# A change to a kernel

A Trainium2 kernel in Tile. Each change is traced through the code before it is run; then its result is given, and at the end why.

## The inputs

From the reference program:

~~~python
D_MODEL = 1024
BATCH = 1
SEQ = 1024
DEPTH = 1
MEM_LEN = 256
EXPAND = 2
D_MIX = EXPAND * D_MODEL
GLA_HEADS = 4
GLA_HEAD_K = 128
GLA_HEAD_V = 256
GLA_KEY_WIDTH = GLA_HEADS * GLA_HEAD_K
GLA_VAL_WIDTH = GLA_HEADS * GLA_HEAD_V
GLA_LOWRANK = 16
GLA_GATE_TAU = 16.0
HGRN_HEADS = 4
HGRN_HEAD_DIM = 128
HGRN_WIDTH = HGRN_HEADS * HGRN_HEAD_DIM
LB_FLOOR = 1e-30
XATTN_HEADS = 4
XATTN_HEAD_DIM = 128
XATTN_WIDTH = XATTN_HEADS * XATTN_HEAD_DIM
SPLIT_SIZES = (GLA_KEY_WIDTH, GLA_KEY_WIDTH, GLA_VAL_WIDTH, GLA_LOWRANK,
               HGRN_WIDTH, HGRN_WIDTH, HGRN_WIDTH,
               XATTN_WIDTH,
               D_MIX)
D_IN_PROJ = 6160
CHUNK = 16
NORM_EPS = 1e-6
PLE_DIM = 256
CHUNK_2 = 128
A_GROUPS = 8
A_GROUP_DIM = D_MODEL // A_GROUPS
A_WIDTH = A_GROUPS * A_GROUP_DIM
B_HEADS = 8
B_QK_DIM = 64
B_V_DIM = 2 * B_QK_DIM
B_QK_WIDTH = B_HEADS * 2 * B_QK_DIM
B_WIDTH = B_HEADS * B_V_DIM
Q_BLOCK = 128
ROPE_THETA = 10000.0
LN_EPS = 1e-5
RMS_EPS = 1e-5
def setup_inputs(seed=0):
    out = dict(first_inputs(seed))
    for name, value in second_inputs(seed + 1).items():
        if name != "x":
            out[name + "_2"] = value
    return out
def setup_inputs(seed=0):
    import zlib
    import numpy as np
    out = dict(_drawn_inputs(seed))
    spreads = {}
    factors = {'gla_b_gate': 3.449,
     'a_ln_g_2': 35.718,
     'a_ln_b_2': 64.0,
     'a_b_s_2': 8.0,
     'b_lam_q1_2': 3.693,
     'b_lam_k1_2': 8.0,
     'b_lam_q2_2': 64.0,
     'b_lam_k2_2': 64.0,
     'b_subln_g_2': 8.0}
    for name, (base, spread) in spreads.items():
        noise = np.random.default_rng([zlib.crc32(name.encode()), seed]).standard_normal(out[name].shape)
        drawn = base * np.exp(spread * noise) if base else spread * noise
        out[name] = __import__('jax').numpy.asarray(drawn.astype(out[name].dtype))
    for name, factor in factors.items():
        out[name] = (out[name] * factor).astype(out[name].dtype)
    return out
~~~

## The kernel

This version passes the check below. Parts that the changes do not touch are left out, as marked.

~~~python
import math
from contextlib import ExitStack, contextmanager
import numpy as np
import concourse.bass as bass
import concourse.tile as tile
from concourse import mybir
from concourse.masks import make_identity
from concourse._compat import with_exitstack
F32 = mybir.dt.float32
F32R = mybir.dt.float32r
I32 = mybir.dt.int32
U8 = mybir.dt.uint8
AF = mybir.ActivationFunctionType
ALU = mybir.AluOpType
AX = mybir.AxisListType
PSUM = bass.MemoryType.PSUM
P = 128
D = 1024
S = 1024
KT = D // P
NT = S // P
HALF = 512
EPS1 = 1e-6
ALPHA = 2.0 ** 0.25
def _fm(w, c0):
    k = w.shape[0] // P
    return w[:, c0:c0 + P].reshape(k, P, P).transpose(1, 0, 2).reshape(P, k * P)
def _tm(w, c0, half):
    x = w[half * 512:(half + 1) * 512, c0:c0 + 256]
    return x.reshape(4, P, 256).transpose(1, 0, 2).reshape(P, 1024)
def _rm(w, k):
    return w[k * P:(k + 1) * P, :]
GQ, GK, GV, GLR, HQ, HF, HI, XQ, GATE = 0, 512, 1024, 2048, 2064, 2576, 3088, 3600, 4112
UNITS = [("x", h) for h in range(4)] + [("g", h) for h in range(4)] + [("h", h) for h in range(4)]
# ... lines 35 to 40 left out
    def proj(u):
        kind, h = u
        if kind == "x":
            return [_fm(w_in, XQ + h * P)]
        if kind == "g":
            return [_fm(w_in, GQ + h * P), _fm(w_in, GK + h * P),
                    _tm(w_in, GV + h * 256, 0), _tm(w_in, GV + h * 256, 1)]
        r = [_fm(w_in, HF + h * P), _fm(w_in, HQ + h * P)]
        if h % 2 == 0:
            r += [_tm(w_in, HI + h * P, 0), _tm(w_in, HI + h * P, 1)]
        return r
    def mixed(u):
        kind, h = u
        return {"x": (1536 + h * P, 1), "g": (h * 256, 2), "h": (1024 + h * P, 1)}[kind]
    def gates(u):
        c0, n = mixed(u)
        return [_fm(w_in, GATE + c0 + f * P) for f in range(n)]
    def wout(u):
        c0, n = mixed(u)
        return [_rm(w_out, c0 // P + f) for f in range(n)]
# ... lines 61 to 73 left out
def level_masks():
    j = np.arange(P)[:, None]
    m = np.zeros((P, 8, 64), bool)
    for l in range(7):
        half = 1 << l
        i = np.arange(64)
        pos = (i // half) * 2 * half + half + i % half
        m[:, l] = ((j // (2 * half)) == (pos // (2 * half))[None]) & ((j % (2 * half)) < half)
        if l == 0:
            m[:, 0] |= (j == pos[None])
    m[:, 7] = j == (2 * np.arange(64))[None]
    return m.reshape(P, 512).astype(np.float32)
def columns(v):
    return np.ascontiguousarray(np.asarray(v).reshape(-1, P).T)
class Ctx:
    pass
def mm3(nc, ps, terms):
    n, done = len(terms), []
    for i, (lh, ll, rh, rl) in enumerate(terms):
        done.append(nc.tensor.matmul(ps, lhsT=lh, rhs=rh, start=i == 0, stop=False))
        done.append(nc.tensor.matmul(ps, lhsT=lh, rhs=rl, start=False, stop=False))
        done.append(nc.tensor.matmul(ps, lhsT=ll, rhs=rh, start=False, stop=i == n - 1))
    return done
def f32(ap):
    return ap.bitcast(F32)
def split(nc, h, l, x, eng=None):
    nc.scalar.activation(h, x, AF.Copy)
    (eng or nc.gpsimd).tensor_tensor(l, x, f32(h), ALU.subtract)
def weight_piece(c, src, dst=None, eng=None):
    raw = c.raw.tile([P, 1024], F32, name="wraw", tag="wraw")
    c.nc.sync.dma_start(raw, src)
    if dst is None:
        dst = (c.wp.tile([P, 1024], F32R, name="wh", tag="wh", bufs=3), c.wp.tile([P, 1024], F32R, name="wl", tag="wl", bufs=3))
    split(c.nc, *dst, raw, eng)
    return dst
@with_exitstack
def first_block(ctx, tc, c, ins, y, q_dram):
    nc = tc.nc
    hpool = ctx.enter_context(tc.tile_pool(name="h", bufs=1))
    c.ps1 = ctx.enter_context(tc.tile_pool(name="ps1", bufs=3, space=PSUM))
    c.ps2 = ctx.enter_context(tc.tile_pool(name="ps2", bufs=3, space=PSUM))
    c.raw = ctx.enter_context(tc.tile_pool(name="raw1", bufs=2))
    c.masks = hpool.tile([P, 512], U8, name="masks")
    wp = c.wp
    wst = ins["ws1"]
    c.wi = 0
    def piece(dst=None, eng=None):
        c.wi += 1
        return weight_piece(c, wst[c.wi - 1], dst, eng)
    def fm(ps, w, xh, xl, n=KT):
        h, l = w
        mm3(nc, ps, [(h[:, k * P:(k + 1) * P], l[:, k * P:(k + 1) * P], xh[k], xl[k]) for k in range(n)])
    def tm(ps, w2, xh, xl, t):
        terms = []
        for k in range(KT):
            h, l = w2[k // 4]
            kk = k % 4
            terms.append((xh[k][:, t * P:(t + 1) * P], xl[k][:, t * P:(t + 1) * P],
                          h[:, kk * 256:(kk + 1) * 256], l[:, kk * 256:(kk + 1) * 256]))
        mm3(nc, ps, terms)
    hxH = [c.hx.tile([P, KT, HALF], F32R, name=f"hH{s}", tag=f"H{s}") for s in range(2)]
    hxL = [c.hx.tile([P, KT, HALF], F32R, name=f"hL{s}", tag=f"L{s}") for s in range(2)]
# ... lines 136 to 138 left out
    def evac_hl(dh, dl, ps, scale_ap):
        nc.scalar.activation(dh, ps, AF.Copy, scale=scale_ap)
        nc.vector.scalar_tensor_tensor(dl, ps, scale_ap, f32(dh), op0=ALU.mult, op1=ALU.subtract)
    HH = [[hH[k][s] for k in range(KT)] for s in range(2)]
    HL = [[hL[k][s] for k in range(KT)] for s in range(2)]
    cur = Ctx()
    late = []
    NTMP = 5
    def tmp(tag, n=HALF, bufs=2, dt=F32):
        return cur.pool.tile([P, n], dt, name=tag, tag=tag, bufs=bufs)
    def T(n=HALF):
        return tmp("t", HALF, NTMP)[:, :n]
    def U():
        return tmp("u", HALF, 3)
    def a_tile():
        return c.ps1.tile([P, 512], F32, name="mm", tag="a")
    def b_tile(name):
        return c.ps2.tile([P, 512], F32, name=name, tag="b")
    def project(dst_fn):
        w = piece()
        for s in range(2):
            ps = a_tile()
            fm(ps, w, HH[s], HL[s])
            dst_fn(s, ps)
    def project_tm(dst_fn):
        w2 = (piece(), piece())
        for t2 in range(4):
            ps = a_tile()
            for i in range(2):
                t = 2 * t2 + i
                s, tt = t // 4, t % 4
                tm(ps[:, i * 256:(i + 1) * 256], w2, HH[s], HL[s], tt)
            dst_fn(t2, ps)
    def soft_parts(ps, bias):
        ab = U()
        if bias is None:
            nc.scalar.activation(ab, ps, AF.Abs)
        else:
            nc.scalar.activation(ab, ps, AF.Abs, bias=bias)
        nc.scalar.activation(ab, ab, AF.Exp, scale=-1.0)
        nc.scalar.activation(ab, ab, AF.Ln, bias=1.0)
        return ab
    def gates(nf, place=0):
        gT = []
        for f in range(nf):
            g2 = [tmp(f"gt{f + place}{s}", bufs=1) for s in range(2)]
            def dst(s, ps):
                ab = soft_parts(ps, None)
                nc.vector.scalar_tensor_tensor(ab, ps, 0.0, ab, op0=ALU.min, op1=ALU.subtract)
                nc.scalar.activation(ab, ab, AF.Exp)
                nc.vector.tensor_tensor(g2[s], ps, ab, ALU.mult)
            project(dst)
            gT.append(g2)
        return gT
    def finish(un, s, ons, o_src, wcol):
        for on, (ap, r) in zip(ons, o_src):
            nc.scalar.activation(on, ap, AF.Copy, scale=r)
        def rest():
            for f, g in enumerate(un.g):
                pt = b_tile("tr")
                for ch, on in enumerate(ons):
                    nc.tensor.transpose(pt[:, ch * P:(ch + 1) * P], on[:, f * P:(f + 1) * P], c.ident)
                nc.vector.scalar_tensor_tensor(g[s], pt, c.vec[:, wcol + f:wcol + f + 1], g[s], op0=ALU.mult, op1=ALU.mult)
        late.append(rest)
# ... lines 203 to 221 left out
    def square_sums(ot, ss):
        ons = []
        for ch in range(4):
            on = tmp("on", 256, 4)[:, :ot[ch].shape[-1]]
            nc.scalar.activation(on, ot[ch], AF.Square, accum_out=ss[:, ch:ch + 1])
            ons.append(on)
        return ons
    def new_o():
        return c.ps2.tile([P, 512], F32, name="o", tag="o", bufs=2)
    def new_v():
        return [cur.pool.tile([P, 4, 256], F32, name="v", tag="v", bufs=3) for s in range(2)]
    def project_v(v):
        project_tm(lambda t2, ps: nc.scalar.activation(
            v[t2 // 2][:, 2 * (t2 % 2):2 * (t2 % 2) + 2, :], ps.rearrange("p (t e) -> p t e", t=2), AF.Copy))
    qsc = 128.0 ** -0.5
    class Xattn:
        nf = 1
        def __init__(self, h):
            self.h = h
        def proj(self):
            self.q = [tmp("q", bufs=3) for s in range(2)]
            project(lambda s, ps: nc.scalar.activation(self.q[s], ps, AF.Copy))
        def mix(self, s, hook):
# ... lines 245 to 249 left out
            for c2 in range(2):
                sc = c.ps2.tile([P, 512], F32, name="sc", tag="b")
# ... lines 252 to 265 left out
                pt = c.ps2.tile([P, 512], F32, name="tr", tag="b")
# ... lines 267 to 282 left out
    def scan_half(s, qT, kT, bT, gs, v, dv, S_sb, o_tiles, hook):
        at = AT[c.at_i % 2]
        c.at_i += 1
        at4 = at.rearrange("p (c i) -> p c i", c=4)
        def half_views(t, m):
            v5 = t.rearrange("p (n t m) -> p n t m", t=2, m=m)
            return v5[:, :, 0, :], v5[:, :, 1, :]
        def flat(ap):
            return ap.rearrange("p a b -> p (a b)")
        def prep(l):
            if l == 7:
                return kT, half_views(qT, 1)[0]
            X = T()
            if l == 1:
                Y = T()
# ... lines 298 to 369 left out
        nc.scalar.activation(kd, kd, AF.Exp, scale=gs)
# ... lines 371 to 373 left out
        nc.scalar.activation(qI, bT, AF.Exp, scale=gs)
# ... lines 375 to 378 left out
        pt = b_tile("tr")
# ... lines 380 to 397 left out
    def running(dst, src):
        for ch in range(4):
            sl = slice(ch * P, (ch + 1) * P)
            nc.vector.tensor_tensor_scan(dst[:, sl], cur.ones, src[:, sl], 0.0, ALU.mult, ALU.add)
    class Gla:
        nf = 2
        def __init__(self, h):
            self.h = h
        def proj(self):
# ... lines 407 to 414 left out
            for s in range(2):
# ... lines 416 to 418 left out
                z = U()
                nc.vector.tensor_scalar(z, ps, bias, 0.0, op0=ALU.add, op1=ALU.min)
                nc.gpsimd.tensor_tensor(z, z, ln1, ALU.subtract)
                running(self.b[s], z)
            project(lambda s, ps: nc.scalar.activation(self.q[s], ps, AF.Copy, scale=qsc))
            project(lambda s, ps: nc.vector.tensor_copy(self.k[s], ps))
            project_v(self.v)
            self.S = tmp("S", 256, 1)
        def mix(self, s, hook):
            o2 = [new_o(), new_o()]
            ot = [o2[ch // 2][:, (ch % 2) * 256:(ch % 2) * 256 + 256] for ch in range(4)]
            scan_half(s, self.q[s], self.k[s], self.b[s], 1.0 / 16.0, self.v[s], 256, self.S, ot, hook)
            ss = tmp("ssu", 4)
            ons = square_sums(ot, ss)
            r = rstd_of(cur.pool, ss, 4, 1.0 / 256, EPS1, "g")
            finish(self, s, ons, [(ot[ch], r[:, ch:ch + 1]) for ch in range(4)], c.o_gnw)
    class Hgrn:
        nf = 1
        def __init__(self, h, even=None):
            self.h, self.even = h, even
        def proj(self):
# ... lines 440 to 445 left out
            def fgate(s, ps):
                ln1 = soft_parts(ps, None)
                zp = U()
                nc.vector.scalar_tensor_tensor(zp, ps, 0.0, ln1, op0=ALU.max, op1=ALU.add)
                nc.scalar.activation(self.k[s], zp, AF.Exp, scale=-1.0, bias=b0)
                lo = ln1
                nc.vector.scalar_tensor_tensor(lo, ps, 0.0, ln1, op0=ALU.min, op1=ALU.subtract)
                hi = U()
                nc.vector.tensor_scalar(hi, lo, b0, a0, op0=ALU.add, op1=ALU.max)
                nc.vector.tensor_scalar(lo, lo, b0, a0, op0=ALU.add, op1=ALU.min)
                nc.gpsimd.tensor_tensor(lo, lo, hi, ALU.subtract)
                nc.scalar.activation(lo, lo, AF.Exp)
# ... lines 458 to 460 left out
            project(fgate)
            project(lambda s, ps: nc.scalar.activation(self.q[s], ps, AF.Copy))
            if self.even is None:
                self.v = new_v()
                project_v(self.v)
            else:
                self.v = self.even.v
            self.S = tmp("S", 256, 1)
        def mix(self, s, hook):
            o2 = new_o()
            ot = [o2[:, ch * P:(ch + 1) * P] for ch in range(4)]
            f0 = (self.h % 2) * P
            scan_half(s, self.q[s], self.k[s], self.b[s], 1.0, self.v[s][:, :, f0:f0 + P], 128, self.S, ot, hook)
            ss = tmp("ssu", 4)
            ons = square_sums(ot, ss)
            r = rstd_of(cur.pool, ss, 4, 1.0 / 128, EPS1, "g")
            finish(self, s, ons, [(ot[ch], r[:, ch:ch + 1]) for ch in range(4)], c.o_hnw)
    def lowrank():
        G = cur.G = cur.pool.tile([P, S], F32R, name="G")
        WU = cur.WU = cur.pool.tile([P, 512], F32R, name="WU")
        nc.vector.memset(f32(G), 0.0)
        nc.vector.memset(f32(WU), 0.0)
        wl = T(P)
        nc.sync.dma_start(wl, ins["w_glr"])
        wlh = tmp("t", HALF, NTMP, F32R)[:, :P]
        wll = tmp("t", HALF, NTMP, F32R)[:, :P]
        nc.vector.tensor_copy(wlh, wl)
        nc.vector.tensor_tensor(wll, wl, f32(wlh), ALU.subtract)
        wu = T()[:16]
        nc.sync.dma_start(wu, ins["w_up"])
        nc.vector.tensor_copy(WU[0:16], wu)
        nc.vector.tensor_copy(WU[32:48], wu)
# ... lines 493 to 501 left out
    def norm_rows(src, dst, name):
        ss = tmp("ssn", 2, 3)
        for i in range(2):
            nc.scalar.activation(dst[i], src[:, i * HALF:(i + 1) * HALF], AF.Square, accum_out=ss[:, i:i + 1])
        nc.vector.tensor_tensor(ss[:, 0:1], ss[:, 0:1], ss[:, 1:2], ALU.add)
        r = rstd_of(cur.pool, ss[:, 0:1], 1, 1.0 / D, EPS1, name)
        for i in range(2):
            nc.vector.tensor_scalar(dst[i], src[:, i * HALF:(i + 1) * HALF], r[:, 0:1], None, op0=ALU.mult)
    def transposed(rows, k, dh, dl, w):
        n = len(rows) * P
        ps = c.ps2.tile([P, 512], F32, name="tr", tag="b")
        for t, r in enumerate(rows):
            j = k % 4
            nc.tensor.transpose(ps[:, t * P:(t + 1) * P], r[k // 4][:, j * P:(j + 1) * P], c.ident)
        evac_hl(dh, dl, ps[:, :n], w)
    def prologue():
        mt = [cur.pool.tile([P, D], F32, name="v", tag="v", bufs=3) for t in range(2)]
        for t in range(2):
            nc.sync.dma_start(mt[t], ins["mem"][t * P:(t + 1) * P])
        for t in range(NT):
            (nc.sync if t < 2 else nc.gpsimd).dma_start(y[t], ins["x"][t * P:(t + 1) * P])
        mh = [tmp("t", HALF, NTMP, F32R) if k < NTMP else tmp("u", HALF, 3, F32R) for k in range(KT)]
        mH = [m[:, :256] for m in mh]
        mL = [m[:, 256:] for m in mh]
        rows = []
        for t in range(2):
            r = [tmp("b", bufs=3), tmp("gt0%d" % t, bufs=1)]
            norm_rows(mt[t], r, "m")
            rows.append(r)
        for k in range(KT):
            transposed(rows, k, mH[k], mL[k], c.vec[:, c.o_mnw + k:c.o_mnw + k + 1])
        c.mkT = cur.pool.tile([P, 4, 256], F32, name="v", tag="v", bufs=3)
        c.mv = cur.pool.tile([P, 2, 512], F32, name="v", tag="v", bufs=3)
        for s in range(2):
            rows = []
            for t in range(4 * s, 4 * s + 4):
                r = [tmp("q", bufs=3), tmp("k", bufs=3)] if t % 2 == 0 else [tmp("b", bufs=3), tmp("gt1%d" % (t // 2 % 2), bufs=1)]
                norm_rows(y[t], r, "x")
                rows.append(r)
            for k in range(KT):
                transposed(rows, k, hH[k][s], hL[k][s], c.vec[:, c.o_nw + k:c.o_nw + k + 1])
        for h in range(4):
            ps = a_tile()
            fm(ps[:, :256], piece(), mH, mL)
            nc.vector.tensor_copy(c.mkT[:, h], ps[:, :256])
        for g in range(2):
            w2 = (piece(), piece())
            ps = a_tile()
            for t in range(2):
                tm(ps[:, t * 256:(t + 1) * 256], w2, mH, mL, t)
            nc.vector.tensor_copy(c.mv[:, :, g * 256:(g + 1) * 256], ps.rearrange("p (t e) -> p t e", t=2))
    ug = tc.tile_pool(name="ug", bufs=1)
    cur.pool = ug.__enter__()
    nc.scalar.preload_act_table_set("natural_log_exp_and_others")
    cur.ones = cur.pool.tile([P, P], F32, name="ones")
    nc.gpsimd.memset(cur.ones, 1.0)
    AT = [cur.pool.tile([P, HALF], F32, name=f"AT{i}") for i in range(2)]
# ... lines 559 to 566 left out
    lbt = cur.pool.tile([P, 20], F32, name="lbt")
# ... lines 568 to 574 left out
    nc.vector.tensor_scalar(A0, lb, 1e-30, None, op0=ALU.max)
    nc.scalar.activation(A0, A0, AF.Ln, scale=float(2.0 ** 50))
    nc.vector.tensor_scalar(A0, A0, -50.0 * math.log(2.0), None, op0=ALU.add)
    nc.scalar.activation(B0, lb, AF.Ln, bias=1.0, scale=-1.0)
    units = []
    for kind, h in UNITS:
        units.append(Xattn(h) if kind == "x" else Gla(h) if kind == "g" else Hgrn(h, units[-1] if h % 2 else None))
    units[0].proj()
    STEP = 10000
    base = tc.cur_priority
    last = units[-1]
    for i, un in enumerate(units):
        base += STEP
        @contextmanager
        def beside(offset=STEP // 2):
            tc.cur_priority, p0 = base + offset, tc.cur_priority
            yield
            tc.cur_priority = p0
        def first():
            if late:
                late.pop()()
            with beside():
                if i:
                    outproj(units[i - 1].g)
                if un is not last:
                    un.g = gates(un.nf)
        def second():
            late.pop()()
        tc.cur_priority = base
        if un is not last:
            un.mix(0, first)
            un.mix(1, second)
            tc.cur_priority = base + STEP * 3 // 4
            units[i + 1].proj()
            if units[i + 1] is last:
                last.g = gates(last.nf, 1)
    XH = [None, None]
    XL = [None, None]
# ... lines 613 to 615 left out
    def ple_weights():
        PW = [c.hx.tile([P, 4, 1024], F32R, name="PW", tag=tag) for tag in ("H1", "L1")]
        for k in range(4):
            piece((PW[0][:, k], PW[1][:, k]), nc.vector if k == 1 else nc.gpsimd)
        return PW
    def ple_products(PW, tiles, acc):
        for t in tiles:
            js = slice(t * P, (t + 1) * P)
            qt = cur.pool.tile([P, D], F32, name="v", tag="v", bufs=3)
            for n in range(2):
                cs = slice(n * HALF, (n + 1) * HALF)
                ps = acc()
                mm3(nc, ps, [(PW[0][:, k, js], PW[1][:, k, js], PW[0][:, 2 + k, cs], PW[1][:, 2 + k, cs]) for k in range(2)])
                nc.scalar.activation(qt[:, cs], ps, AF.Copy, scale=0.5 / ALPHA)
            nc.sync.dma_start(q_dram[js], qt)
    def final_norm(t):
        ss = tmp("ssf", 2)
        yh = [y[t][:, i * HALF:(i + 1) * HALF] for i in range(2)]
        for i in range(2):
            nc.scalar.activation(tmp("q", bufs=3), yh[i], AF.Square, accum_out=ss[:, i:i + 1])
        nc.vector.tensor_tensor(ss[:, 0:1], ss[:, 0:1], ss[:, 1:2], ALU.add)
        r = rstd_of(cur.pool, ss[:, 0:1], 1, 1.0 / D, EPS1, "f")
        for i in range(2):
            nc.vector.scalar_tensor_tensor(yh[i], yh[i], r[:, 0:1], fw[i], op0=ALU.mult, op1=ALU.mult)
    def x1_half(s):
        for t in range(4 * s, 4 * s + 4):
            final_norm(t)
        XH[s] = c.hx.tile([P, KT, HALF], F32R, name=f"XH{s}", tag=f"H{s}")
        XL[s] = c.hx.tile([P, KT, HALF], F32R, name=f"XL{s}", tag=f"L{s}")
        for t in range(4 * s, 4 * s + 4):
            j = (t % 4) * P
            for kk in range(2):
                ps = a_tile()
                for i in range(4):
                    k = 4 * kk + i
                    nc.tensor.transpose(ps[:, i * P:(i + 1) * P], y[t][:, k * P:(k + 1) * P], c.ident)
                dh = XH[s][:, 4 * kk:4 * kk + 4, j:j + P]
                dl = XL[s][:, 4 * kk:4 * kk + 4, j:j + P]
# ... lines 654 to 656 left out
    def ple_gate(g, t2, w2):
        s = t2 // 2
        ps = a_tile()
        for i in range(2):
            tm(ps[:, i * 256:(i + 1) * 256], w2, [XH[s][:, k] for k in range(KT)], [XL[s][:, k] for k in range(KT)], 2 * (t2 % 2) + i)
        cs = slice(256 * g, 256 * (g + 1))
        sg = U()
        def rest(src):
            q = T()
            nc.scalar.dma_start(q.rearrange("p (t e) -> p t e", t=2),
                                q_dram[2 * t2 * P:(2 * t2 + 2) * P, cs].rearrange("(t p) e -> p t e", p=P))
            nc.scalar.activation(sg, src, AF.Tanh, scale=0.5)
            nc.vector.scalar_tensor_tensor(sg, sg, 1.0, q, op0=ALU.add, op1=ALU.mult)
            for i in range(2):
                yc = y[2 * t2 + i][:, cs]
                nc.vector.tensor_tensor(yc, yc, sg[:, i * 256:(i + 1) * 256], ALU.add)
        if g or s:
            rest(ps)
            return None
        nc.scalar.activation(sg, ps, AF.Copy)
        return lambda: rest(sg)
    early = []
    wg = []
    NP = 4
    def first():
        late.pop()()
        with beside():
            outproj(units[-2].g)
            wg.append(ple_weights())
            ple_products(wg[0], range(NP), a_tile)
    def second():
        late.pop()()
        with beside():
            wg.extend(outproj(last.g, (0,)))
            x1_half(0)
            w0 = (piece(), piece())
            early.extend(ple_gate(0, t2, w0) for t2 in range(2))
            wg.append(w0)
    tc.cur_priority = base
    last.mix(0, first)
    last.mix(1, second)
    with beside(STEP // 2 + 500):
        ple_products(wg[0], range(NP, NT), new_o)
    late.pop()()
    outproj(last.g, (1,), wg[1:2])
    x1_half(1)
    for e in early:
        e()
    for g in range(4):
        w2 = (piece(), piece()) if g else wg[2]
        for t2 in range(0 if g else 2, 4):
            ple_gate(g, t2, w2)
    for t in range(NT):
        nc.sync.dma_start(c.z_dram[t * P:(t + 1) * P], y[t])
    ug.__exit__(None, None, None)
    return XH, XL
BF16 = mybir.dt.bfloat16
EPS2 = 1e-5
LAM0 = 0.8 - 0.6 * math.exp(-0.3 * 0)
UA, VA, ZA, QH, KH, VH, ZB, GA, GB = (1024 * i for i in range(9))
def ahead(first, second, n=8):
    first(0)
    for i in range(n):
        if i + 1 < n:
            first(i + 1)
        second(i)
def order_b(gate, product):
    for e in range(8):
        product(e)
        if 2 <= e < 6:
            gate(e + 2)
def beside(h):
    if h < 0:
        return [("v", 0), ("k", 0), ("q", 0)]
    if h == 6:
        return [("z", 6), ("k", 7), ("q", 7), ("g", 0)]
    if h == 7:
        return [("z", 7), ("g", 1), ("g", 2), ("g", 3)]
    return [("k", h + 1), ("v", h + 1), ("q", h + 1)] if h % 2 else [("z", h), ("k", h + 1), ("z", h + 1), ("q", h + 1)]
def pace(tc, h, steps, dense):
    if not steps:
        return
    order = [0]
    for b in range(7):
        order += [2 * b + 2, 2 * b + 1]
    order.append(15)
    n = len(dense)
    info = mybir.DependencyInfo(mybir.DependencyClass.NoSync, mybir.DependencyReason.DATA)
    last = -1
    for j, m in enumerate(dense):
        k = PACE(h, j, n) if PACE else -1
        if k > last and k < 16:
            tc.add_manual_dep(m.ins, steps[order[k]].ins.name, info, reason="pace")
            last = k
def PACE(h, j, n):
    return min(15, int(19 * j / n) - 1) if h == 7 else int(16 * j / n) - 1 if h == 6 else -1
def stream2(w_in, w_a, w_b, w_out):
    out = []
    def tm(w, c0):
        out.extend([_tm(w, c0, 0), _tm(w, c0, 1)])
    def fm(w, c0):
        return lambda i: out.append(_fm(w, c0 + i * P))
    for h0 in range(-1, 8):
        for what, h in beside(h0):
            if what == "v":
                tm(w_in, VH + h * P)
            else:
                out.append(_fm(w_in, {"k": KH, "q": QH, "z": ZB, "g": GB}[what] + h * P))
    order_b(fm(w_in, GB), fm(w_b, 0))
    for g in range(4):
        tm(w_in, VA + 256 * g)
    ahead(fm(w_in, UA), fm(w_in, ZA))
    ahead(fm(w_in, GA), fm(w_a, 0))
    for n in range(2):
        for k2 in range(4):
            x = w_out[k2 * 256:(k2 + 1) * 256, n * HALF:(n + 1) * HALF]
            out.append(x.reshape(2, P, HALF).transpose(1, 0, 2).reshape(P, 1024))
    return np.stack(out)
def second_block(tc, c, ins, y, XH, XL, out):
    nc = tc.nc
    c.log = []
    wst = ins["ws2"]
    wi = [0]
    stack = ExitStack()
    def pool(name, **kw):
        return tc.tile_pool(name=name, bufs=1, reuse_waits="tile", **kw)
    ps1 = stack.enter_context(pool("psa", space=PSUM))
    def pt(tag, bufs, n=HALF):
        return ps1.tile([P, n], F32, name=tag, tag=tag, bufs=bufs)
    def acc():
        return pt("a", 2)
    def tr():
        return pt("b", 1)
    def piece(dst=None):
        wi[0] += 1
        return weight_piece(c, wst[wi[0] - 1], dst)
    def fm(ps, w, xh, xl):
        h, l = w
        c.log += mm3(nc, ps, [(h[:, k * P:(k + 1) * P], l[:, k * P:(k + 1) * P], xh[k], xl[k]) for k in range(KT)])
    def tm(ps, w2, xh, xl):
        c.log += mm3(nc, ps, [(xh[k], xl[k], w2[k // 4][0][:, (k % 4) * 256:(k % 4 + 1) * 256],
                      w2[k // 4][1][:, (k % 4) * 256:(k % 4 + 1) * 256]) for k in range(KT)])
    def big(name, tag, shape=(KT, HALF)):
        return c.hx.tile([P, *shape], F32R, name=name, tag=tag)
    half = [slice(s * HALF, (s + 1) * HALF) for s in range(2)]
    s_dram = nc.dram_tensor("s_scratch", (D, S), F32, kind="Internal").ap()
    c.raw = stack.enter_context(pool("raw2"))
    tt = stack.enter_context(pool("tt"))
    rope = stack.enter_context(pool("rope"))
    def T(dt=F32):
        return tt.tile([P, HALF], dt, name="t", tag="t", bufs=5)
    def xs(s):
        return [XH[s][:, k] for k in range(KT)], [XL[s][:, k] for k in range(KT)]
    def xt(t):
        s, j = t // 4, (t % 4) * P
        return [XH[s][:, k, j:j + P] for k in range(KT)], [XL[s][:, k, j:j + P] for k in range(KT)]
    def project(dst):
        w = piece()
        for s in range(2):
            ps = acc()
            fm(ps, w, *xs(s))
            dst(s, ps)
    def project_tm(dst):
        w2 = (piece(), piece())
        for t2 in range(4):
            ps = acc()
            for i in range(2):
                tm(ps[:, i * 256:(i + 1) * 256], w2, *xt(2 * t2 + i))
            dst(t2, ps)
    R = list(y)
    def pair(name):
        return [rope.tile([P, HALF], F32, name=name, tag="sg", bufs=4) for s in range(2)]
    Ct, St = pair("Ct"), pair("St")
    invf = c.vec[:, c.o_invf:c.o_invf + 1]
    sgn = c.vec[:, c.o_sgn:c.o_sgn + 1]
    MAGIC = 1.5 * 2.0 ** 23
    C1 = 6.28125
    pi2 = 2 * math.pi
    c2 = float(np.floor((pi2 - C1) * 2 ** 22) / 2 ** 22)
    c3 = pi2 - C1 - c2
    for s in range(2):
        pi_ = T(I32)
        nc.sync.dma_start(pi_, ins["pos"][half[s]].partition_broadcast(P))
        ang = T()
        nc.vector.tensor_copy(ang, pi_)
        nc.vector.tensor_scalar(ang, ang, invf, None, op0=ALU.mult)
        n = T()
        nc.vector.tensor_scalar(n, ang, 1.0 / pi2, MAGIC, op0=ALU.mult, op1=ALU.add)
        nc.vector.tensor_scalar(n, n, MAGIC, None, op0=ALU.subtract)
        for cc in (C1, c2, c3):
            nc.vector.scalar_tensor_tensor(ang, n, -cc, ang, op0=ALU.mult, op1=ALU.add)
        nc.vector.tensor_scalar(ang, ang, 3.1415925, -3.1415925, op0=ALU.min, op1=ALU.max)
        nc.scalar.activation(n, ang, AF.Abs)
        nc.vector.tensor_scalar(n, n, -1.0, math.pi / 2, op0=ALU.mult, op1=ALU.add)
        nc.scalar.activation(Ct[s], n, AF.Sin)
        nc.scalar.activation(St[s], ang, AF.Sin)
        nc.vector.tensor_scalar(St[s], St[s], sgn, None, op0=ALU.mult)
    sg = {}
    def gate(e, early=False):
        sg[e] = [T(), T()] if early else pair("sg")
        project(lambda s, ps: nc.scalar.activation(sg[e][s], ps, AF.Tanh, scale=0.5))
    with pool("att") as ap:
        def tmp(tag, n=HALF, bufs=2, dt=F32):
            return ap.tile([P, n], dt, name=tag, tag=tag, bufs=bufs)
        def rotated(s, ps, scale):
            kr = T()
            nc.scalar.activation(kr, ps, AF.Copy, scale=scale)
            ks = T()
            for q in range(4):
                nc.sync.dma_start(ks[32 * (q ^ 1):32 * (q ^ 1) + 32], kr[32 * q:32 * q + 32])
            nc.gpsimd.tensor_tensor(kr, kr, Ct[s], ALU.mult)
            nc.gpsimd.tensor_tensor(ks, ks, St[s], ALU.mult)
            nc.vector.tensor_tensor(kr, kr, ks, ALU.add)
            return kr
        def rows(m):
            return slice(64 * m, 64 * m + 64), slice(64 - 64 * m, 128 - 64 * m)
        K, Q, V = {}, {}, {}
        def kproj(h):
            K[h] = [tmp(f"K{m}", S, 2, F32R) for m in range(2)]
            def dst(s, ps):
                kr = rotated(s, ps, 1.0)
                for m in range(2):
                    own, oth = rows(m)
                    nc.scalar.activation(K[h][m][own, half[s]], kr[own], AF.Copy)
                    nc.vector.tensor_tensor(K[h][m][oth, half[s]], kr[own], f32(K[h][m][own, half[s]]), ALU.subtract)
            project(dst)
        def qproj(h):
            Q[h] = [[[tmp(f"Q{m}{s}{p}", HALF, 1, F32R) for p in range(2)] for s in range(2)] for m in range(2)]
            def dst(s, ps):
                kr = rotated(s, ps, 0.125)
                for m in range(2):
                    own, oth = rows(m)
                    qh, ql = Q[h][m][s]
                    nc.scalar.activation(qh[own], kr[own], AF.Copy)
                    nc.vector.tensor_tensor(ql[own], kr[own], f32(qh[own]), ALU.subtract)
                    nc.sync.dma_start(f32(qh[oth]), f32(qh[own]))
                    nc.sync.dma_start(f32(ql[oth]), f32(ql[own]))
            project(dst)
        def vproj(h):
            v = [ap.tile([P, 4, 256], F32, name="v", tag=f"v{i}") for i in ((2,) if h % 4 else (0, 1))]
            if h % 4:
                v.append(y[7].rearrange("p (t e) -> p t e", t=4))
            V[h] = V[h + 1] = v
            project_tm(lambda t2, ps: nc.scalar.activation(
                v[t2 // 2][:, 2 * (t2 % 2):2 * (t2 % 2) + 2, :], ps.rearrange("p (t e) -> p t e", t=2), AF.Copy))
        def zproj(h):
            if h == 7:
                R[7] = tmp("K0", S, 2)
            def dst(s, ps):
                rs = R[h][:, half[s]]
                nc.scalar.activation(rs, ps, AF.Tanh, scale=0.5)
                nc.vector.scalar_tensor_tensor(rs, rs, 1.0, ps, op0=ALU.add, op1=ALU.mult)
            project(dst)
        late = []
        LATE = 2
        def attend(h):
            steps = []
            f0 = (h % 2) * P
            for s in range(2):
                o4 = pt("o", 1)
                st = tmp("st", 20)
                sm, ss, s2, r = [st[:, 0:4], st[:, 4:8]], st[:, 8:12], st[:, 12:16], st[:, 16:20]
                for ii in range(4):
                    i = 4 * s + ii
                    n = (i + 1) * P
                    pr = [tmp("P0", 1024, 2), tmp("P1", 1024, 1)]
                    small = tmp("small", 4)
                    for m in range(2):
                        sc = pt("s", 2, 1024)
                        for c0 in range(0, n, HALF):
                            w = max(min(HALF, n - c0), 256)
                            last = c0 + HALF >= n
                            qh, ql = (q[:, ii * P:(ii + 1) * P] for q in Q[h][m][s])
                            o_ = sc[:, c0:c0 + w]
                            nc.tensor.matmul(o_, lhsT=qh, rhs=K[h][m][:, c0:c0 + w], start=True, stop=False)
                            nc.tensor.matmul(o_, lhsT=ql, rhs=K[h][m][:, c0:c0 + w], start=False, stop=not last)
                            if last:
                                sc_last = nc.tensor.matmul(sc[:, i * P:n], lhsT=idb, rhs=mneg, start=False, stop=True)
                        mx = small[:, m:m + 1]
                        nc.vector.tensor_reduce(mx, sc[:, :n], AX.X, ALU.max, negate=True)
                        nc.scalar.activation(pr[m][:, :n], sc[:, :n], AF.Exp, bias=mx, accum_out=sm[m][:, ii:ii + 1])
                    steps.append(sc_last)
                    rr = small[:, 2:4]
                    nc.vector.reciprocal(rr[:, 0:1], sm[1][:, ii:ii + 1])
                    nc.vector.scalar_tensor_tensor(rr[:, 1:2], sm[0][:, ii:ii + 1], nlam, rr[:, 0:1], op0=ALU.mult, op1=ALU.mult)
                    nc.vector.scalar_tensor_tensor(pr[0][:, :n], pr[1][:, :n], rr[:, 1:2], pr[0][:, :n], op0=ALU.mult, op1=ALU.add)
                    for j0 in range(0, i + 1, 4):
                        aT = ap.tile([P, 4, P], F32, name="aT", tag="aT", bufs=3)
                        nj = min(4, i + 1 - j0)
                        tp = tr()
                        for j in range(nj):
                            nc.tensor.transpose(tp[:, j * P:(j + 1) * P], pr[0][:, (j0 + j) * P:(j0 + j + 1) * P], c.ident)
                        nc.scalar.activation(aT[:, :nj], tp[:, :nj * P].rearrange("p (j q) -> p j q", q=P), AF.Copy)
                        for j in range(nj):
                            pv_last = nc.tensor.matmul(o4[:, ii * P:(ii + 1) * P], lhsT=aT[:, j], rhs=V[h][j0 // 4][:, j, f0:f0 + P],
                                             start=j0 + j == 0, stop=j0 + j == i)
                    steps.append(pv_last)
                    if late and ii == LATE:
                        late.pop()()
                ob = ap.tile([P, 4, P], F32, name="ob", tag="ob", bufs=1)
                nc.scalar.activation(ob, o4.rearrange("p (t e) -> p t e", t=4), AF.Copy)
                for ii in range(4):
                    jk = tmp("jk", P, 1, BF16)
                    nc.scalar.activation(jk, ob[:, ii], AF.Square, accum_out=ss[:, ii:ii + 1])
                nc.vector.scalar_tensor_tensor(s2, sm[0], EPS2, sm[0], op0=ALU.mult, op1=ALU.mult)
                nc.vector.scalar_tensor_tensor(s2, ss, 1.0 / P, s2, op0=ALU.mult, op1=ALU.add)
                nc.gpsimd.tensor_tensor(r, s2, c.mhalf[:, :4], ALU.pow)
                nc.vector.tensor_tensor(ob, ob, r.unsqueeze(2).broadcast_to([P, 4, P]), ALU.mult)
                def gate_o(s=s, ob=ob):
                    tp = tr()
                    for ii in range(4):
                        nc.tensor.transpose(tp[:, ii * P:(ii + 1) * P], ob[:, ii], c.ident)
                    rs = R[h][:, half[s]]
                    nc.vector.scalar_tensor_tensor(y[7][:, half[s]] if h == 7 and s else rs, tp, gsub[:, 0:1], rs,
                                                   op0=ALU.mult, op1=ALU.mult)
                late.append(gate_o)
            return steps
        def constants():
            lv = T()[:, :256]
            nc.sync.dma_start(lv, ins["lamv"].partition_broadcast(P))
            lam = ap.tile([P, 4], F32, name="lam")
            nc.vector.tensor_tensor(lv[:, 0:128], lv[:, 0:128], lv[:, 128:256], ALU.mult)
            nc.vector.tensor_reduce(lam[:, 0:2], lv[:, 0:128].rearrange("p (a b) -> p a b", a=2), AX.X, ALU.add)
            nc.scalar.activation(lam[:, 0:2], lam[:, 0:2], AF.Exp)
            nc.vector.tensor_tensor(lam[:, 2:3], lam[:, 0:1], lam[:, 1:2], ALU.subtract)
            nc.vector.tensor_scalar(lam[:, 3:4], lam[:, 2:3], LAM0, -1.0, op0=ALU.add, op1=ALU.mult)
            nlam = lam[:, 3:4]
            gsub = ap.tile([P, 1], F32, name="gsub")
            nc.vector.tensor_scalar(gsub, c.vec[:, c.o_sub:c.o_sub + 1], 0.5 * (1.0 - LAM0), None, op0=ALU.mult)
            mneg = ap.tile([P, P], BF16, name="mneg")
            nc.gpsimd.memset(mneg, 0.0)
            nc.gpsimd.affine_select(out=mneg, in_=mneg, pattern=[[-1, P]], compare_op=ALU.is_ge, fill=-1e30, base=0, channel_multiplier=1)
            idb = ap.tile([P, P], BF16, name="idb")
            nc.vector.tensor_copy(idb, c.ident)
            return nlam, gsub, mneg, idb
        for h in range(-1, 8):
            if h == 0:
                nlam, gsub, mneg, idb = constants()
            todo = beside(h)
            if ("z", h) in todo:
                p0 = tc.cur_priority
                tc.cur_priority += 2000
                zproj(h)
                tc.cur_priority = p0
                todo = todo[1:]
            steps = attend(h) if h >= 0 else []
            c.log = []
            for what, h2 in todo:
                {"k": kproj, "q": qproj, "v": vproj, "z": zproj, "g": lambda e: gate(e, e < 2)}[what](h2)
            pace(tc, h, steps, c.log)
        late.pop()()
        nc.gpsimd.tensor_copy(y[7][:, half[0]], R[7][:, half[0]])
    R = y
    def gated(e, YH, YL, done):
        w = piece()
        for s in range(2):
            ps = acc()
            fm(ps, w, [m[:, half[s]] for m in YH], [m[:, half[s]] for m in YL])
            g = sg[e][s]
            nc.vector.scalar_tensor_tensor(g, g, 1.0, ps, op0=ALU.add, op1=ALU.mult)
            done(e, s, g)
        del sg[e]
    bp = stack.enter_context(pool("branches"))
    def Y(i, dt=F32R):
        return bp.tile([P, S], dt, name=f"Y{i}", tag=f"Y{i}")
    def tmp(tag, n=HALF, bufs=2, dt=F32):
        return bp.tile([P, n], dt, name=tag, tag=tag, bufs=bufs)
    place = (0, 1, 4, 6, 8, 3, 5, 7, 9, 10, 11, 12, 13, 14, 15, 2)
    Ys = [Y(i) for i in range(2 * KT)]
    YH = [Ys[place[2 * k]] for k in range(KT)]
    YL = [Ys[place[2 * k + 1]] for k in range(KT)]
    turn = [0]
    def split_half(h, l, x):
        turn[0] += 1
        nc.scalar.activation(h, x, AF.Copy)
        eng = nc.gpsimd if turn[0] % 3 == 0 else nc.vector
        eng.tensor_tensor(l, x, f32(h), ALU.subtract)
    for s in range(2):
        for k in range(KT):
            split_half(YH[k][:, half[s]], YL[k][:, half[s]], R[k][:, half[s]])
    order_b(gate, lambda e: gated(e, YH, YL, lambda e, s, g: nc.sync.dma_start(s_dram[e * P:(e + 1) * P, half[s]], g)))
    SA = y
    def spatial():
        wsT = Y(15, F32).rearrange("p (g t) -> p g t", g=8)
        nc.scalar.dma_start(wsT, ins["wsT"].rearrange("s (g t) -> s g t", g=8))
        nc.gpsimd.affine_select(out=wsT, in_=wsT, pattern=[[0, 8], [1, P]], compare_op=ALU.is_ge, fill=0.0, base=0, channel_multiplier=-1)
        bias = Y(14, F32).rearrange("p (g t) -> p g t", g=8)
        nc.scalar.dma_start(bias, ins["abs"].partition_broadcast(P).rearrange("p (g t) -> p g t", g=8))
        nc.vector.tensor_scalar(bias, bias, 0.5, None, op0=ALU.mult)
        alg = tmp("alg", 8, 1)
        nc.vector.tensor_scalar(alg, c.vec[:, c.o_alg:c.o_alg + 8], 0.5, None, op0=ALU.mult)
        halves = T()[:, :P]
        nc.vector.memset(halves, 0.5)
        for g4 in range(2):
            ps = acc()
            nc.tensor.matmul(ps, lhsT=halves, rhs=wsT[:, 4 * g4:4 * g4 + 4, :], start=True, stop=True)
            for g in range(4 * g4, 4 * g4 + 4):
                nc.vector.scalar_tensor_tensor(bias[:, g], ps[:, (g % 4) * P:(g % 4 + 1) * P], c.vec[:, c.o_alb + g:c.o_alb + g + 1],
                                               bias[:, g], op0=ALU.mult, op1=ALU.add)
        return wsT, bias, alg
    st6 = [tmp(f"st6{n}", 12, 1) for n in range(NT)]
    def stats(n, i):
        nc.vector.bn_stats(st6[n][:, 6 * i:6 * i + 6], SA[n][:, half[i]])
    def sgu(n):
        va = SA[n]
        mv = tmp("mv", 3)
        nc.vector.bn_aggr(mv[:, :2], st6[n])
        rs = c.rstd_of(bp, mv[:, 1:2], 1, 1.0, EPS2, "v")
        nc.vector.scalar_tensor_tensor(mv[:, 2:3], mv[:, 0:1], -1.0, rs, op0=ALU.mult, op1=ALU.mult)
        for i in range(2):
            nc.scalar.activation(va[:, half[i]], va[:, half[i]], AF.Identity, scale=rs[:, 0:1], bias=mv[:, 2:3])
        ps = pt("s", 2, 1024)
        for g in range(8):
            nc.tensor.matmul(ps[:, g * P:(g + 1) * P], lhsT=va[:, g * P:(g + 1) * P], rhs=wsT[:, g], start=True, stop=True)
        for g in range(8):
            nc.vector.scalar_tensor_tensor(va[:, g * P:(g + 1) * P], ps[:, g * P:(g + 1) * P],
                                           alg[:, g:g + 1], bias[:, g], op0=ALU.mult, op1=ALU.add)
    for g in range(4):
        def vdst(t2, ps):
            for i in range(2):
                n = 2 * t2 + i
                nc.scalar.activation(SA[n][:, 256 * g:256 * (g + 1)], ps[:, i * 256:(i + 1) * 256], AF.Gelu)
                if g % 2:
                    stats(n, g // 2)
                if g == 3:
                    sgu(n)
# ... lines 1083 to 1085 left out
    YH = [Y(k) for k in range(KT)]
    YL = [Y(8 + k) for k in range(KT)]
    ug = {}
    def uproj(g):
        ug[g] = [T(), T()]
        project(lambda s, ps: nc.scalar.activation(ug[g][s], ps, AF.Gelu))
    def zproj(g):
        def dst(s, ps):
            u = ug[g][s]
            for n in range(4):
                ns = slice(n * P, (n + 1) * P)
                nc.vector.tensor_tensor(u[:, ns], u[:, ns], SA[4 * s + n][:, g * P:(g + 1) * P], ALU.mult)
            zg = T()
            nc.scalar.activation(zg, ps, AF.Tanh, scale=0.5)
            nc.vector.scalar_tensor_tensor(zg, zg, 1.0, ps, op0=ALU.add, op1=ALU.mult)
            nc.vector.tensor_tensor(zg, zg, u, ALU.mult)
            split(nc, YH[g][:, half[s]], YL[g][:, half[s]], zg)
        project(dst)
        del ug[g]
    ahead(uproj, zproj)
    def gate_a(e):
        nc.scalar.dma_start(R[e], s_dram[e * P:(e + 1) * P])
        gate(e)
    ahead(gate_a, lambda e: gated(e, YH, YL, lambda e, s, g: nc.gpsimd.tensor_tensor(R[e][:, half[s]], g, R[e][:, half[s]], ALU.add)))
    MH = [big(f"MH{s}", f"H{s}") for s in range(2)]
    ML = [big(f"ML{s}", f"L{s}") for s in range(2)]
    for s in range(2):
        for k in range(KT):
            split_half(MH[s][:, k], ML[s][:, k], R[k][:, half[s]])
    def two(w):
        return [tuple(x[:, half[i]] for x in w) for i in range(2)]
    WO = [[], []]
    raw = [T(), T()]
    for i in range(2):
        nc.sync.dma_start(raw[i], wst[wi[0]][:, half[i]])
    wi[0] += 1
    for i in range(2):
        WO[0].append((T(F32R), T(F32R)))
        split(nc, *WO[0][-1], raw[i])
    for k2 in range(3):
        WO[0] += two(piece())
    for k2 in range(4):
        WO[1] += two(piece((Y(k2), Y(4 + k2))))
    z = [Y(8 + t, F32) for t in range(NT)]
    for t in range(NT):
        nc.scalar.dma_start(z[t], c.z_dram[t * P:(t + 1) * P])
    lg, lb = pair("lg"), pair("lb")
    for i in range(2):
        nc.scalar.dma_start(lg[i], ins["ln_g"][half[i]].partition_broadcast(P))
        nc.scalar.dma_start(lb[i], ins["ln_b"][half[i]].partition_broadcast(P))
    for n in range(2):
        for t in range(NT):
            s, j = t // 4, (t % 4) * P
            ps = acc()
            mm3(nc, ps, [(MH[s][:, k, j:j + P], ML[s][:, k, j:j + P], *WO[n][k]) for k in range(KT)])
            zs = z[t][:, half[n]]
            nc.vector.scalar_tensor_tensor(zs, ps, 0.5 / ALPHA, zs, op0=ALU.mult, op1=ALU.add)
            if n == 0:
                st6[t] = tmp(f"st6{t}", 12, 1)
            nc.vector.bn_stats(st6[t][:, 6 * n:6 * n + 6], zs)
            if n == 1:
# ... lines 1147 to 1150 left out
                for i in range(2):
                    zi = z[t][:, half[i]]
                    nc.scalar.activation(zi, zi, AF.Identity, scale=rs[:, 0:1], bias=mv[:, 2:3])
                    nc.vector.tensor_tensor(zi, zi, lg[i], ALU.mult)
                    (nc.vector if t == NT - 1 else nc.gpsimd).tensor_tensor(zi, zi, lb[i], ALU.add)
                    nc.sync.dma_start(out[t * P:(t + 1) * P, half[i]], zi)
    stack.close()
def rstd_of(c, pool, ss, n, scale, eps, name):
    nc = c.nc
    ms = pool.tile([P, n], F32, name=f"ms{name}", tag="ms", bufs=2)
    nc.vector.tensor_scalar(ms, ss, scale, eps, op0=ALU.mult, op1=ALU.add)
    r = pool.tile([P, n], F32, name=f"rs{name}", tag="rs", bufs=3)
    nc.gpsimd.tensor_tensor(r, ms, c.mhalf[:, :n], ALU.pow)
    return r
@with_exitstack
def kernel_body(ctx, tc, ins, offsets, out):
# ... lines 1167 to 1169 left out
    c.nc = nc
    c.rstd_of = lambda *a: rstd_of(c, *a)
    cp = ctx.enter_context(tc.tile_pool(name="const", bufs=1))
    c.wp = ctx.enter_context(tc.tile_pool(name="weights", bufs=1))
    c.hx = ctx.enter_context(tc.tile_pool(name="hx", bufs=1))
    c.ident = cp.tile([P, P], F32, name="ident")
    make_identity(nc, c.ident)
    c.mhalf = cp.tile([P, 8], F32, name="mhalf")
    nc.vector.memset(c.mhalf, -0.5)
    c.vec = cp.tile([P, ins["vec"].shape[1]], F32, name="vec")
    nc.gpsimd.dma_start(c.vec, ins["vec"])
    y = [cp.tile([P, D], F32, name=f"y{t}") for t in range(NT)]
    q_dram = nc.dram_tensor("q_scratch", (S, D), F32, kind="Internal").ap()
    c.z_dram = nc.dram_tensor("z_scratch", (S, D), F32, kind="Internal").ap()
    XH, XL = first_block(tc, c, ins, y, q_dram)
    second_block(tc, c, ins, y, XH, XL, out)
def _layout(inp):
    vecs, off = [], {}
    def add(key, a):
        off[key] = sum(v.shape[1] for v in vecs)
        vecs.append(a)
    for key, name in (("o_nw", "norm_w"), ("o_mnw", "mem_norm_w"), ("o_gb", "gla_b_gate"), ("o_gnw", "gla_norm_w"),
                      ("o_hlb", "hgrn_lower_bounds"), ("o_hnw", "hgrn_norm_w"), ("o_xnw", "xattn_norm_w"),
# ... lines 1193 to 1195 left out
    add("o_invf", np.tile(inv, 4)[:, None])
    add("o_sgn", np.tile(np.repeat(np.array([-1.0, 1.0], np.float32), 32), 2)[:, None])
# ... lines 1198 to 1217 left out
def kernel(**inputs):
    import concourse.bacc as _bacc
    from concourse.bass_utils import run_bass_kernel_spmd as _run
    laid, off = _layout({k: np.asarray(v) for k, v in inputs.items()})
    nc = _bacc.Bacc("TRN2", target_bir_lowering=False, num_devices=1)
    arrays, ins = {}, {}
    for name, a in laid.items():
        arrays[f"in_{name}_dram"] = a
        ins[name] = nc.dram_tensor(f"in_{name}_dram", a.shape, mybir.dt.from_np(a.dtype), kind="ExternalInput").ap()
    out = nc.dram_tensor("out_0_dram", (S, D), F32, kind="ExternalOutput").ap()
# ... lines 1228 to 1232 left out
~~~

## The check

Each version is built for the chip and then run in the instruction-level simulator with its race detector on. The run must end, and the outputs must be finite and agree with the reference within bounds. A version can fail by a data race, a semaphore race, a deadlock, NaN or inf, wrong values, a read of memory that it has not written, or a refusal by the build. The simulator fills memory that was never written with NaN and refuses most reads of bytes that still belong to an earlier tile. Tile gives a tile its slot at its first write; tiles of one tag take their slots in the order in which the code first writes them, while other ready work may be reordered; a deadlock over slots is found when the kernel is built.

## Change 1, to the kernel above

~~~diff
--- before.py
+++ after.py
@@ -723,15 +723,15 @@
 def order_b(gate, product):
     for e in range(8):
         product(e)
-        if 2 <= e < 6:
-            gate(e + 2)
+        if 2 <= e < 5:
+            gate(e + 3)
 def beside(h):
     if h < 0:
         return [("v", 0), ("k", 0), ("q", 0)]
     if h == 6:
         return [("z", 6), ("k", 7), ("q", 7), ("g", 0)]
     if h == 7:
-        return [("z", 7), ("g", 1), ("g", 2), ("g", 3)]
+        return [("z", 7), ("g", 1), ("g", 2), ("g", 3), ("g", 4)]
     return [("k", h + 1), ("v", h + 1), ("q", h + 1)] if h % 2 else [("z", h), ("k", h + 1), ("z", h + 1), ("q", h + 1)]
 def pace(tc, h, steps, dense):
     if not steps:
@@ -749,7 +749,7 @@
             tc.add_manual_dep(m.ins, steps[order[k]].ins.name, info, reason="pace")
             last = k
 def PACE(h, j, n):
-    return min(15, int(19 * j / n) - 1) if h == 7 else int(16 * j / n) - 1 if h == 6 else -1
+    return min(15, int(23 * j / n) - 1) if h == 7 else int(12 * j / n) - 1
 def stream2(w_in, w_a, w_b, w_out):
     out = []
     def tm(w, c0):
@@ -852,9 +852,17 @@
         nc.scalar.activation(St[s], ang, AF.Sin)
         nc.vector.tensor_scalar(St[s], St[s], sgn, None, op0=ALU.mult)
     sg = {}
-    def gate(e, early=False):
-        sg[e] = [T(), T()] if early else pair("sg")
+    def gate(e, tiles=None):
+        sg[e] = tiles or pair("sg")
         project(lambda s, ps: nc.scalar.activation(sg[e][s], ps, AF.Tanh, scale=0.5))
+    def beside_gate(e):
+        if e < 4:
+            gate(e, [T(), T()] if e < 2 else None)
+        else:
+            sg[e] = pt("s", 2, 1024)
+            w = piece()
+            for s in range(2):
+                fm(sg[e][:, half[s]], w, *xs(s))
     with pool("att") as ap:
         def tmp(tag, n=HALF, bufs=2, dt=F32):
             return ap.tile([P, n], dt, name=tag, tag=tag, bufs=bufs)
@@ -1002,12 +1010,12 @@
             steps = attend(h) if h >= 0 else []
             c.log = []
             for what, h2 in todo:
-                {"k": kproj, "q": qproj, "v": vproj, "z": zproj, "g": lambda e: gate(e, e < 2)}[what](h2)
+                {"k": kproj, "q": qproj, "v": vproj, "z": zproj, "g": beside_gate}[what](h2)
             pace(tc, h, steps, c.log)
         late.pop()()
         nc.gpsimd.tensor_copy(y[7][:, half[0]], R[7][:, half[0]])
     R = y
-    def gated(e, YH, YL, done):
+    def gated(e, YH, YL, done, after=None):
         w = piece()
         for s in range(2):
             ps = acc()
@@ -1016,6 +1024,8 @@
             nc.vector.scalar_tensor_tensor(g, g, 1.0, ps, op0=ALU.add, op1=ALU.mult)
             done(e, s, g)
         del sg[e]
+        if after:
+            after()
     bp = stack.enter_context(pool("branches"))
     def Y(i, dt=F32R):
         return bp.tile([P, S], dt, name=f"Y{i}", tag=f"Y{i}")
@@ -1034,7 +1044,13 @@
     for s in range(2):
         for k in range(KT):
             split_half(YH[k][:, half[s]], YL[k][:, half[s]], R[k][:, half[s]])
-    order_b(gate, lambda e: gated(e, YH, YL, lambda e, s, g: nc.sync.dma_start(s_dram[e * P:(e + 1) * P, half[s]], g)))
+    def gate_4():
+        ps = sg[4]
+        sg[4] = [T(), T()]
+        for s in range(2):
+            nc.scalar.activation(sg[4][s], ps[:, half[s]], AF.Tanh, scale=0.5)
+    order_b(gate, lambda e: gated(e, YH, YL, lambda e, s, g: nc.sync.dma_start(s_dram[e * P:(e + 1) * P, half[s]], g),
+                                  gate_4 if e == 0 else None))
     SA = y
     def spatial():
         wsT = Y(15, F32).rearrange("p (g t) -> p g t", g=8)
~~~

### Trace

1. The hunks, in order.
- `order_b`: the condition becomes `2 <= e < 5` and the call `gate(e + 3)`. This moves the weight order in `stream2` and the gate order in the kernel, and it touches pool tag "sg" and PSUM tag "a".
- `beside(7)`: gains `("g", 4)`, which is one more piece and 48 more entries in `c.log`.
- `PACE`: new ratios, and `h` from 0 to 5 is now paced too.
- `gate`: takes tiles, or `pair("sg")` by default. `beside_gate` is new: gates 0 and 1 go to tag "t", 2 and 3 to "sg", and 4 to a PSUM tile of tag "s" with no activation.
- The dispatch entry for "g" becomes `beside_gate`.
- `gated`: gains `after`, run after `del sg[e]`.
- The `order_b` call: `gate_4`, run after product 0, moves gate 4 from PSUM into two "t" tiles.

2. Is the weight stream still in step with its reader? The packer emits GB pieces 0 at h = 6 and 1, 2, 3, 4 at h = 7. `order_b` then gives products 0, 1, 2, GB 5, product 3, GB 6, product 4, GB 7, products 5, 6, 7. The kernel takes a piece in `gate`, one in the else branch of `beside_gate`, and one in each `gated`; `gate_4` takes none. Both sides iterate the same `beside` and `order_b`, so every piece index agrees and each gate from 0 to 7 occurs once. Closed.

3. Does `PACE` make a circular order? In the last case n is 4 × 48 = 192, since each `fm` logs 24 products and there are two halves. At j = 0, k = -1. At j = 96, k = int(11.5) - 1 = 10. At j = 134, int(16.05) - 1 = 15, which is `order[15] = 15`, the final value product. Gate 4 starts at j = 144, after that point. For h from 0 to 6, k ends at 10 or 11 and never passes 15. For h = -1 `pace` returns at `if not steps`. The dense products come later in the code than the steps they follow, and `attend(h)` reads K, Q and V made in earlier trips; the `z` that an even h's `gate_o` needs is issued before `c.log = []` and is unpaced. No edge back was found. Closed.

4. Can gate 4 hold a PSUM tile of tag "s"? The tags are "a" 2 banks, "b" 1, "o" 1 and "s" 2 × 1024 fp32 = 4 banks, 8 in all, and the pool is unchanged. The score tiles of `attend(7)` are written earlier in the code, so gate 4 takes a slot after them. The next "s" tiles are in `sgu`, after `gate_4` has read it. Each half is 512 fp32, which is one bank, as the Trainium skill's PSUM page requires of one matmul's output. Both halves start with `start=i == 0` in separate banks, so neither clears the other's bits. ScalarE may read PSUM, and `ps = sg[4]` names the tile before `sg[4]` is replaced. Closed.

5. Does tag "t" with 5 slots hold? Gates 0 and 1 hold 4, leaving 1. `gated(0)` frees 2 once its writes to `s_dram` have read them, so `gate_4` finds 3 places for 2 tiles. `gate_4` needs nothing that comes later. Closed.

6. Does tag "sg" with 4 slots hold? `return [rope.tile([P, HALF], F32, name=name, tag="sg", bufs=4) for s in range(2)]` takes two per call. Following it by hand:
- Ct and St take 4. Their last readers are `kproj(7)` and `qproj(7)` in trip 6.
- Gate 2 takes 2 and gate 3 takes 2, so all 4 are full.
- Products 0 and 1 free "t" tiles only.
- Product 2 frees gate 2's pair, and gate 5 takes it: full, with 3 and 5.
- Product 3 frees gate 3's pair, and gate 6 takes it: full, with 5 and 6.
- Product 4 frees gate 4's tiles, which `sg[4] = [T(), T()]` put in tag "t". No "sg" slot comes free.
- Gate 7 then calls `sg[e] = tiles or pair("sg")` while gates 5 and 6 hold all 4.

Gate 7's first tile therefore has to wait for gate 5's tile to be released. That tile's last readers are the `scalar_tensor_tensor` and the store in `gated(5)`, which stands later in the code.

7. Can product 5 run ahead of gate 7's tanh and break the wait? The tanh is blocked on its output slot, but TensorE need not be. Gate 7 is `project`, with `ps = acc()` for s = 0 and again for s = 1, and `acc` is `pt("a", 2)`. Its two accumulators fill both slots of tag "a", and each is released only by its tanh. `gated(5)` begins with `ps = acc()`, the third tile in code order of that tag. First writes within a tag follow code order, so product 5 cannot take a slot before gate 7's two.

The cycle is: product 5's accumulator needs gate 7's accumulator released; that needs gate 7's tanh; that needs an "sg" slot; that slot needs gate 5's tile released; that needs product 5. Gate 6's pair gives no way out, since product 6 follows product 5 on "a".

8. Was this order sound before the change? Formerly gate 4 after product 2, 5 after 3, 6 after 4 and 7 after 5 each followed the release of one "sg" pair, because gate 4 itself held an "sg" pair that product 4 gave back. The change moved gate 4 to tag "t" and moved gate 7 a product earlier, so the release before gate 7 is of the wrong tag. The imbalance is 2 tiles, on every schedule.

9. The left-out lines in the second block lie inside the loop after `sgu` and near the final norm, so they come after gate 7 and cannot release gate 5 or 6.

10. Weighing. The weight order, the pacing, the PSUM hold and the "t" tiles all close. The certain fault is the slot cycle between tags "sg" and "a" at gate 7 against product 5. It depends on no timing. A deadlock over slots is found when the kernel is built, so the forecast is a deadlock reported there, ahead of any values.

Verdict before the run: it deadlocks (chance of passing: 4 in 100).

### Result

The version deadlocked.

~~~text
DeadlockException: Deadlock detected!
Tile Y15_17304 (needed by I-17305, InstDMACopy from kernel.py::1057) is waiting for a slot of tag 'Y15' (without tag= or offset=, a tile's tag is its name) of pool 'branches' (bufs=1); all of that tag's slots are held by Y15_15943.
Tile Y14_17307 (needed by I-17308, InstDMACopy from kernel.py::1060) is waiting for a slot of tag 'Y14' (without tag= or offset=, a tile's tag is its name) of pool 'branches' (bufs=1); all of that tag's slots are held by Y14_15942.
Tile sg_16400 (needed by I-16433, InstActivation from kernel.py::857) is waiting for a slot of tag 'sg' (without tag= or offset=, a tile's tag is its name) of pool 'rope' (bufs=4); all of that tag's slots are held by sg_16160, sg_16161, sg_16280, sg_16281.
Tile a_16466 (needed by I-16467, InstMatmult from kernel.py::93) is waiting for a slot of tag 'a' (without tag= or offset=, a tile's tag is its name) of pool 'psa' (bufs=2); all of that tag's slots are held by a_16408, a_16434.
Tile wraw_16654 (needed by I-16655, InstDMACopy from kernel.py::104) is waiting for a slot of tag 'wraw' (without tag= or offset=, a tile's tag is its name) of pool 'raw2' (bufs=1); all of that tag's slots are held by wraw_16648.
Tile wh_16650 (needed by I-16652, InstActivation from kernel.py::100) is waiting for a slot of tag 'wh' (without tag= or offset=, a tile's tag is its name) of pool 'weights' (bufs=3); all of that tag's slots are held by wh_16462, wh_16522, wh_16582.
If the tiles on a line above must be live at the same time, raise bufs= for their tag or give some of them another tag.
  line 1244, in kernel: with tile.TileContext(nc, schedule_with_timeline_sim=True) as tc:
~~~

## Trying a fix

Steps 6 and 7 found it: sg_16400 is gate 7's tile, behind the four "sg" tiles of gates 5 and 6; a_16408 and a_16434 are its accumulators, and a_16466 is product 5's. The other waits follow. Giving gate 7 "t" tiles keeps the new order.

~~~diff
--- before.py
+++ after.py
@@ -1050,5 +1050,6 @@
         for s in range(2):
             nc.scalar.activation(sg[4][s], ps[:, half[s]], AF.Tanh, scale=0.5)
-    order_b(gate, lambda e: gated(e, YH, YL, lambda e, s, g: nc.sync.dma_start(s_dram[e * P:(e + 1) * P, half[s]], g),
+    order_b(lambda e: gate(e, [T(), T()] if e == 7 else None),
+            lambda e: gated(e, YH, YL, lambda e, s, g: nc.sync.dma_start(s_dram[e * P:(e + 1) * P, half[s]], g),
                                   gate_4 if e == 0 else None))
     SA = y
~~~

Gates 5 and 6 keep the four "sg" slots, and gate 7 writes two of the five "t" slots. Products 0 and 1 have returned four by then, and gate 4 holds at most two, so two are free without product 5. The weight order is unchanged. `halves` and `uproj` take "t" later in the code, after product 7 can release the pair. The remaining risk is a fault that the build's deadlock hid, such as a race. Chance of passing: 88 in 100.

The patched version passed the check.

The pass bears out that two free "t" slots for gate 7 break the cycle. The patch cures the fault for the check, and takes back no hunk of the change: the gate order, pacing and PSUM hold all stay. Placing gate 7 after product 5 in `order_b` would also free a pair in time. No hunk was run alone, and the patched version was not run on a chip.

## Why change 1 failed

The rule comes from the stated check: a tile takes its slot at its first write, and tiles of one tag are first written in code order, so a request that finds every slot of its tag taken needs a release on that tag which does not itself wait for the request. Before the change, gates 4 to 7 each followed the product that gave back an "sg" pair: products 2, 3, 4 and 5.

On a chip. The build stops while the instructions are being ordered, so no program exists and nothing reaches a chip.

The trace in hindsight. Steps 6 and 7 decided it: the "sg" count by hand, then the "a" accumulators that close the cycle. Step 7 is loose in one place: `gated(5)` begins with `w = piece()`, not with `ps = acc()`. The cycle is the same, since its accumulator `a_16466` is still the tile that waits.

Step 3 is borne out so far as the check goes: the patched version passed with the pacing unchanged. Its "10 or 11" is loose: for h from 0 to 6, `int(12 * j / n) - 1` ends at 10, since j stays below n. Step 9 leaned on left-out lines by their place in the code.

To carry over. When a change moves one stage's result from one pool tag to another, or a request ahead of a release, recount, at every later request on the old tag, which release supplies its slot, and check whether that release waits, through any tag, for the blocked writer.
